# A change to a kernel

A Trainium2 kernel in Tile. Each change is traced through the code before it is run; then its result is given, and at the end why.

## The inputs

From the reference program:

~~~python
D_MODEL = 1024
BATCH = 1
SEQ = 1024
DEPTH = 1
N_META = 16
CHUNK = 64
META_PAD = (-N_META) % CHUNK
GLA_H = 4
GLA_DK = D_MODEL // 2 // GLA_H
GLA_DV = D_MODEL // GLA_H
GLA_LR = 16
GLA_TAU = 16.0
ML_H = 4
ML_DK = D_MODEL // 2 // ML_H
ML_DV = D_MODEL // ML_H
ML_CONV = 4
ML_F_BIAS = 3.0
D_FF = ((8 * D_MODEL // 3) + 127) // 128 * 128
FFN_CONV = 3
EPS = 1e-6
GLA_QK = GLA_H * GLA_DK
GLA_V = GLA_H * GLA_DV
ML_QK = ML_H * ML_DK
ML_V = ML_H * ML_DV
IN_SIZES = (GLA_QK, GLA_QK, GLA_V, GLA_V, GLA_LR,
            ML_QK, ML_QK, ML_V, ML_V, ML_H, ML_H,
            D_MODEL, D_MODEL)
N_IN = sum(IN_SIZES)
kernel_name = 'hybrid_gla_mlstm_convffn_meta'
_drawn_inputs = setup_inputs
def setup_inputs(seed: int = 0) -> dict:
    key = jax.random.key(seed)
    ks = jax.random.split(key, 24)
    nrm = lambda k, shape, s: jax.random.normal(k, shape, jnp.float32) * s
    f_off = sum(IN_SIZES[:10])
    b_in = nrm(ks[4], (DEPTH, N_IN), 0.02)
    b_in = b_in.at[:, f_off:f_off + ML_H].add(ML_F_BIAS)
    return {
        'x': jax.random.normal(ks[0], (BATCH, SEQ, D_MODEL), jnp.float32),
        'meta': nrm(ks[1], (N_META, D_MODEL), 1.0),
        'norm_mix': 1.0 + nrm(ks[2], (DEPTH, D_MODEL), 0.02),
        'w_in': nrm(ks[3], (DEPTH, D_MODEL, N_IN), D_MODEL ** -0.5),
        'b_in': b_in,
        'gla_w_gate': nrm(ks[5], (DEPTH, GLA_LR, GLA_QK), GLA_LR ** -0.5),
        'gla_b_gate': nrm(ks[6], (DEPTH, GLA_QK), 0.02),
        'gla_norm': 1.0 + nrm(ks[7], (DEPTH, GLA_DV), 0.02),
        'ml_conv_w': nrm(ks[8], (DEPTH, ML_CONV, 2 * ML_QK), ML_CONV ** -0.5),
        'ml_conv_b': nrm(ks[9], (DEPTH, 2 * ML_QK), 0.02),
        'ml_norm': 1.0 + nrm(ks[10], (DEPTH, ML_V), 0.02),
        'w_branch_gla': nrm(ks[11], (DEPTH, GLA_V, D_MODEL), GLA_V ** -0.5),
        'w_branch_ml': nrm(ks[12], (DEPTH, ML_V, D_MODEL), ML_V ** -0.5),
        'w_out': nrm(ks[13], (DEPTH, D_MODEL, D_MODEL), D_MODEL ** -0.5),
        'norm_ffn': 1.0 + nrm(ks[14], (DEPTH, D_MODEL), 0.02),
        'ffn_w_up': nrm(ks[15], (DEPTH, D_MODEL, 2 * D_FF), D_MODEL ** -0.5),
        'ffn_conv_w': nrm(ks[16], (DEPTH, FFN_CONV, 2 * D_FF), FFN_CONV ** -0.5),
        'ffn_conv_b': nrm(ks[17], (DEPTH, 2 * D_FF), 0.02),
        'ffn_w_down': nrm(ks[18], (DEPTH, D_FF, D_MODEL), D_FF ** -0.5),
        'norm_final': 1.0 + nrm(ks[19], (D_MODEL,), 0.02),
    }
def setup_inputs(seed=0):
    import zlib
    import numpy as np
    out = dict(_drawn_inputs(seed))
    spreads = {}
    factors = {'norm_mix': 3.16,
     'gla_b_gate': 8.0,
     'gla_norm': 8.0,
     'ml_conv_b': 64.0,
     'ml_norm': 64.0,
     'norm_ffn': 11.501,
     'ffn_conv_b': 11.531,
     'norm_final': 8.065}
    for name, (base, spread) in spreads.items():
        noise = np.random.default_rng([zlib.crc32(name.encode()), seed]).standard_normal(out[name].shape)
        drawn = base * np.exp(spread * noise) if base else spread * noise
        out[name] = __import__('jax').numpy.asarray(drawn.astype(out[name].dtype))
    for name, factor in factors.items():
        out[name] = (out[name] * factor).astype(out[name].dtype)
    return out
~~~

## The kernel

This version passes the check below. Parts that the changes do not touch are left out, as marked.

~~~python
from contextlib import ExitStack, nullcontext
from itertools import islice
import concourse.bass as bass
import concourse.tile as tile
from concourse import mybir
from concourse._compat import with_exitstack
from concourse.masks import make_identity
F32 = mybir.dt.float32
F32R = mybir.dt.float32r
U8 = mybir.dt.uint8
AF = mybir.ActivationFunctionType
OP = mybir.AluOpType
PSUM = bass.MemoryType.PSUM
DRAM = bass.MemoryType.DRAM
P = 128
D = 1024
NM = 16
SEQ = 1024
T = NM + SEQ
NK = D // P
NP = SEQ + 2
# ... lines 22 to 26 left out
NJ = FF // P
# ... lines 28 to 37 left out
def hybrid_kernel(ctx, tc, x, meta, norm_mix, w_in, b_in, gla_w_gate, gla_b_gate, gla_norm,
# ... lines 39 to 52 left out
    wp = wctx.enter_context(tc.tile_pool(name="wp", bufs=3))
# ... lines 54 to 107 left out
    def prep(src, shape, name):
        if name == "gk1":
            raw = hd.tile([P, T], F32, name="wr_" + name, tag="raw", bufs=1)[:, :NK * P].rearrange(
                "p (k n) -> p k n", n=P)
        else:
            raw = wp.tile(shape, F32, name="wr_" + name, tag="wr", bufs=2)
        nc.sync.dma_start(raw, src)
        wH = wp.tile(shape, F32R, name="wH_" + name, tag="wH")
        wL = wp.tile(shape, F32R, name="wL_" + name, tag="wL")
        with tc.issue_after(held[0]) if held else nullcontext():
            copied[:] = [nc.scalar.activation(wH, raw, AF.Copy).ins]
            parted[:] = [nc.vector.tensor_tensor(wL, raw, wH.bitcast(F32), OP.subtract).ins]
        return wH, wL
# ... lines 121 to 123 left out
    def prep_small():
        raw = wp.tile([P, T], F32, name="wr_lr", tag="gst", bufs=1)[:, :NK * 24].rearrange("p (k n) -> p k n", k=NK)
        at = 0
        for p0, off, n in SMALL:
            nc.sync.dma_start(raw[:, :, at:at + n], w_in[:, off:off + n].rearrange("(k p) n -> p k n", p=P))
            h = lr2[:, :, p0:p0 + n]
            nc.scalar.activation(h, raw[:, :, at:at + n], AF.Copy)
            nc.vector.tensor_tensor(lr2[:, :, 64 + p0:64 + p0 + n], raw[:, :, at:at + n], h.bitcast(F32), OP.subtract)
            at += n
    def small_proj():
        U.get(uk["lr"])
# ... lines 135 to 137 left out
        for t0, n in TH_ALL:
            pt = ps.tile([P, 512], F32, name=f"plr{t0}", tag="pj", bufs=3)
            for k in range(NK):
                first, both = (xL, 64), (xH, P)
                for j, (x, m) in enumerate((both, first) if k < NK - 1 else (first, both)):
# ... lines 143 to 153 left out
    def pack():
        lrs, K = decay_in[0], NM + 1
        nc.gpsimd.memset(wgp.bitcast(F32), 0.0)
        src = lrs[64:64 + K, :3 * P]
        for p0 in (0, 32):
            nc.scalar.activation(wgp[p0:p0 + K], src, AF.Copy)
        nc.vector.tensor_tensor(wgp[64:64 + K], src, wgp[0:K].bitcast(F32), OP.subtract)
# ... lines 161 to 165 left out
    class Units:
# ... lines 167 to 171 left out
        def get(self, u, ahead=2):
            while self.done <= min(u + ahead, len(self.specs) - 1):
                with hp(PRI_W if self.done > 2 else 1):
                    spec = self.specs[self.done]
                    self.got[self.done] = prep(*spec) if spec else prep_small()
                self.done += 1
            return self.got[u]
    PRI_W, PRI_E, PRI_Q, PRI_D, PRI_N = 2500, 2500, 600, 600, 400
    U = Units()
    def proj_cm(u, thirds, base, evac, bank=None):
        wH, wL = U.get(u, 1 if u > 2 else 0)
        for at, (t0, n) in enumerate(thirds):
            if u > 2 and at == 1:
                U.get(u, 2)
            pt = bank(t0) if bank else ps.tile([P, 512], F32, name=f"pj{u}_{t0}", tag="pj", bufs=3)
            pairs = ((wH, xH), (wH, xL), (wL, xH))
            steps = [(k, pair) for k in range(NK) for pair in pairs]
            if u < 3 and t0 == 0:
                steps = [(k, pair) for pair in pairs for k in range(NK)]
            for i, (k, (a, b)) in enumerate(steps):
# ... lines 192 to 207 left out
    def proj_v(us, bB, vt, vm):
        U.get(us[0])
        U.get(us[1], 1)
        S = []
        for j in range(2):
            pt = ps.tile([P, 512], F32, name=f"pv{us[j]}_t", tag="pj", bufs=3)
            i = 0
            for k in range(NK):
                wH, wL = (w[:, k % 4, P * j:P * (j + 1)] for w in U.got[us[k // 4]])
                for a, b in ((wH, xH), (wL, xH), (wH, xL)):
# ... lines 218 to 242 left out
        for c in range(2, NC):
# ... lines 244 to 246 left out
            for k in range(NK):
                wH, wL = U.got[us[k // 4]]
                for a, b in ((xH, wH), (xH, wL), (xL, wH)):
# ... lines 250 to 259 left out
    def u_cm(w, n0, name):
        return U.add(wsrc(w, 0, NK, n0, P), [P, NK, P], name)
    def u_v(n0, name):
        return [U.add(wsrc(w_in, 4 * g, 4, n0, DV), [P, 4, DV], f"{name}{g}") for g in range(2)]
    uk, uq, uv, ugb = {}, {}, {}, {}
    TAIL, COVER, END = (0, 1, 2), (3, 4), (7,)
    def head_units(s):
# ... lines 267 to 270 left out
        if s == 0:
            uk[1] = u_cm(w_in, O_GK + P, "gk1")
            uk["lr"] = U.add()
# ... lines 274 to 286 left out
        small.append((dst, bass.AP(tensor=ap.tensor, offset=ap.offset + off, ap=[[P, n], [1, P]])))
# ... lines 288 to 368 left out
    def turn_x(i):
        c0 = NM + P * (i - 1)
        for g in range(2):
# ... lines 372 to 375 left out
            with hp(40):
                h4 = xH[:, 4 * g:4 * g + 4, c0:c0 + P]
                rounded = nc.scalar.activation(h4, tp, AF.Copy)
                l4 = xL[:, 4 * g:4 * g + 4, c0:c0 + P]
# ... lines 380 to 392 left out
        pt = ps.tile([P, P], F32, name=f"idle{name}", tag="ot", bufs=2)
        for _ in range(n):
# ... lines 395 to 401 left out
        r1s, _ = stat_x(1)
# ... lines 403 to 417 left out
    with tc.issue_after(loads[1]), tc.issue_after(squared[0]), tc.issue_after(rest[0]):
        U.get(0, 0)
        weighed = parted[0]
    hold(rounded.ins)
    with tc.issue_after(loads[1]), tc.issue_after(rest[0]):
        U.get(1, 0)
# ... lines 424 to 427 left out
    with tc.issue_after(weighed):
# ... lines 429 to 433 left out
        with tc.issue_after(loads[3]), tc.issue_after(squared[0]), tc.issue_after(sized[0]):
            U.get(2, 0)
# ... lines 436 to 446 left out
    with tc.issue_after(last.ins):
# ... lines 448 to 457 left out
        for i, b in enumerate((16, 8, 4, 2, 1)):
            mf = mfs[:, P * (i + 1):P * (i + 2)]
            nb = P // (2 * b)
            for odd in range(2):
                half = mf[:, 64 * odd:64 * odd + 64].rearrange("p (n w) -> p n w", w=b)
                for base, sg in (((P - 1) * odd, -1), (b - 1 - (P - 1) * odd, 1)):
                    masked = nc.gpsimd.affine_select(out=half, in_=half, compare_op=OP.is_ge, fill=0.0, base=base,
# ... lines 465 to 467 left out
    def keep_masks():
        nc.vector.tensor_copy(flip, mfs[:, :P])
        for i, b in enumerate((16, 8, 4, 2, 1)):
# ... lines 471 to 483 left out
    def key_query_proj(s):
        h = s % 4
        hh = heads.setdefault(s, {})
        if s < 4:
# ... lines 488 to 491 left out
            if s == 0:
# ... lines 493 to 497 left out
                for i, _ in enumerate(small_proj()):
# ... lines 499 to 539 left out
    def merge_gate_b(j, bank=None, st=None):
        if st is None:
            st = wp.tile([P, T], F32, name=f"gb{j}", tag="gst", bufs=1)
        yield from proj_cm(ugb[j], TH_POST, T0, lambda p, t0, n: nc.scalar.activation(
            st[:, t0:t0 + n], p, AF.Copy), bank)
        nc.scalar.dma_start(gsc["b"][j], st[:, :NP])
    tsc = [dram.tile([4, P, 4, n], F32, name=f"tsc{n}") for n in (258, 256)]
    def token_sums(k, queue):
# ... lines 548 to 550 left out
        def whole(dst, i, c0):
            nc.gpsimd.tensor_tensor(dst, xH[:, i, c0:c0 + 514].bitcast(F32), xL[:, i, c0:c0 + 514].bitcast(F32), OP.add)
# ... lines 553 to 563 left out
        for i, src in enumerate((b[0], b[1], a[1], a[0])):
            for p in range(2):
                stored = queue.dma_start(tsc[p][i, :, k], src[:, 258 * p:258 * p + 258 - 2 * p])
# ... lines 567 to 569 left out
    half = [(m, c) for m in range(NP2) for c in range(2)]
    def half_load(pool, tag, w=256):
        m, c = half.pop(0)
        if w == 256:
            t = pool.tile([P, T], F32, name=f"ts{m}{c}", tag=tag, bufs=1)[:, :D] if pool else tag
        else:
            c //= w
            t = pool.tile([P, 4 * w], F32, name=f"tq{m}{c}", tag=tag, bufs=1)
        t = t.rearrange("p (i n) -> p i n", i=4)
        for k in range(2):
            nc.gpsimd.dma_start(t[:, 2 * k:2 * k + 2], w_dn[P * (2 * m + k):P * (2 * m + k + 1), :].rearrange(
                "p (i n) -> p i n", i=2)[:, :, w * c:w * c + w])
        return t, m, c, w
    def half_sums(t, m, c, w):
        for o, a, b in ((0, 1, 0), (1, 3, 1), (3, 3, 0), (2, 2, 3)):
            nc.gpsimd.tensor_tensor(t[:, o], t[:, a], t[:, b], OP.subtract)
        for i in range(2):
            nc.gpsimd.dma_start(tdn[i][m][:, :, w * c:w * c + w], t[:, 2 * i:2 * i + 2])
    raw_s = hd.tile([P, T], F32R, name="raw_s", tag="raw", bufs=1)
# ... lines 589 to 640 left out
        for _ in range(5):
# ... lines 642 to 656 left out
    def post(s, oraw, om, sc):
        h = s % 4
        g = "g" if s < 4 else "m"
        after = rooted[0]
# ... lines 661 to 668 left out
        for _ in range({3: 2, 6: 3}.get(s, 3)):
            yield
        dst = osc[g][2 * h:2 * h + 2].rearrange("t (q i) n -> i (t q) n", i=32)
        for j in range(2):
# ... lines 673 to 677 left out
            if 4 <= s < 6:
                if j == 0:
                    with tc.issue_after(after.ins):
                        t = half_load(wp, "gst")
                else:
                    half_sums(*t)
# ... lines 684 to 690 left out
    def stacked(dst, src):
        for p0 in (0, 32):
            nc.scalar.activation(dst[p0:p0 + NM], src, AF.Copy)
        nc.vector.tensor_tensor(dst[64:64 + NM], src, dst[:NM].bitcast(F32), OP.subtract)
    def state(name):
        return hd.tile([P, DV + 1], F32, name=name, tag="S", bufs=4)
    def first_decay():
# ... lines 698 to 709 left out
        half = NM + SEQ // 2
        with hp(PRI_E), tc.issue_after(exped.ins), tc.issue_after(lowest.ins):
            for c in (slice(0, half), slice(half, T)):
# ... lines 713 to 715 left out
    def decay(s):
# ... lines 717 to 723 left out
        if s == 3:
            for i, p0 in enumerate((32, 64)):
# ... lines 726 to 728 left out
        for pt, t0, n in pre:
# ... lines 730 to 738 left out
    def gla(s):
# ... lines 740 to 749 left out
        def split_raw(name, raw=raws[0]):
            t = wtile(name, F32R)
            h, l = t[:, :512], t[:, 512:SEQ]
            nc.scalar.activation(h, raw, AF.Copy)
            split_.append(nc.vector.tensor_tensor(l, raw, h.bitcast(F32), OP.subtract).ins)
            return h, l
        def column_sums(pt, hl):
            for i, x in enumerate(hl):
# ... lines 758 to 800 left out
        def level(b, after=None):
# ... lines 802 to 810 left out
            src = [lv(t, b)[:, :, 0, :] for t in (kv, bcv)]
            if b < 32:
                e = pk[:, :512].rearrange("p (i n h w) -> p i n h w", n=64 // b, h=2, w=b)
                pe = [e[:, :, :, 0, :], e[:, :, ::-1, 1, ::-1]]
                src = [[t.rearrange("p (i c n h w) -> p i c n h w", c=2, n=64 // b, h=2, w=b)[:, :, c, :, 0, :]
                        for c in range(2)] for t in (kv, bcv)]
            else:
                pe, src = [pe], [[t] for t in src]
            early = list(zip(pe, *src))
# ... lines 820 to 825 left out
            for eng, (e, k, _) in zip((nc.gpsimd, nc.vector), early):
                eng.tensor_tensor(e, e, k, OP.mult)
# ... lines 828 to 834 left out
        for b in (1, 2, 4, 8, 16, 32, 64):
            if len(made) > (2 if s == 0 else 1):
                c, pk = made.pop(0)
# ... lines 838 to 842 left out
        if len(made) > 2:
            c, pk = made.pop(0)
# ... lines 845 to 852 left out
        c, pk = made.pop(0)
# ... lines 854 to 858 left out
        (_, pk), = made
# ... lines 860 to 949 left out
    def mlstm(s):
# ... lines 951 to 960 left out
        MB = hd.tile([P, T], F32, name=f"MB{s}", tag="raw", bufs=1)
# ... lines 962 to 1069 left out
    def step(gens):
        if gens:
            try:
                next(gens[0])
            except StopIteration:
                gens.pop(0)
# ... lines 1076 to 1084 left out
        for _ in gen:
# ... lines 1086 to 1104 left out
    def product(out, a, b, n, start, stop):
        for k in range(4):
            for j, (x, y) in enumerate(((a[0], b[0]), (a[0], b[1]), (a[1], b[0]))):
# ... lines 1108 to 1110 left out
    def piece(pool, name, p, us_, u2, A, B):
        n = (W0, W1)[p]
        V, X, Y, Z = (pool.tile([P, 512], F32, name=f"{b}{name}_{p}", tag=f"{b}{p}") for b in "VXYZ")
# ... lines 1114 to 1132 left out
        with hp(PRI_E):
            evicted["U"] = nc.scalar.activation(u2, X[:, :n], AF.Copy).ins
# ... lines 1135 to 1138 left out
        prod(Z, "A22", "T4", False, True)
# ... lines 1140 to 1144 left out
    gs = gs_ctx.enter_context(tc.tile_pool(name="gs", bufs=1, side="right", reuse_waits="tile"))
# ... lines 1146 to 1153 left out
    def gate_weights(q):
        rg, ru = (gs.tile([P, NK, P], F32, name=f"gw{i}{q}", tag="wr3") if (2 * q + i) % 3 == 2 else
                  wp.tile([P, NK, P], F32, name=f"gw{i}{q}", tag="wr", bufs=2) for i in range(2))
        for r, g in ((rg, GATES[2 * q]), (ru, GATES[2 * q + 1])):
            nc.sync.dma_start(r, wsrc(w_in, 0, NK, g[0], P))
        def split(src, h, l):
            nc.scalar.activation(h, src, AF.Copy)
            nc.vector.tensor_tensor(l, src, h.bitcast(F32), OP.subtract)
# ... lines 1162 to 1171 left out
        split(rg, *t)
# ... lines 1173 to 1175 left out
        nc.vector.tensor_tensor(s3, rg[:, 0:4], ru[:, 0:4], OP.subtract)
        nc.vector.tensor_tensor(ru[:, 0:4], ru[:, 0:4], ru[:, 4:8], OP.add)
        a["S1"], a["S3"] = halves(place("SA"))
        split(ru[:, 0:4], *a["S1"])
        split(s3, *a["S3"])
        yield
        nc.vector.tensor_tensor(rg[:, 0:4], ru[:, 0:4], rg[:, 0:4], OP.subtract)
        nc.vector.tensor_tensor(rg[:, 4:8], rg[:, 4:8], rg[:, 0:4], OP.subtract)
        t = place("SB")
        split(rg, *t)
        a["S2"], a["S4"] = halves(t)
        yield
        t = gs.tile([P, NK, P], F32R, name=f"gA22{q}", tag="A22")
        a["A22"] = t[:, 0:4], t[:, 4:8]
        split(ru[:, 4:8], *a["A22"])
# ... lines 1191 to 1198 left out
    def token_blocks():
# ... lines 1200 to 1205 left out
        for p, c in enumerate((slice(0, W0), slice(W0, 514))):
# ... lines 1207 to 1214 left out
    def gate_block(name, p):
        c0, n = W0 * p, (W0, W1)[p]
        if name[0] == "T":
            return [t[:, :, c0:c0 + n] for t in TB[int(name[1]) - 1]]
        k0, c0 = 4 * int(name[1]) - 4, c0 + T0 + 512 * int(name[2]) - 512
        return [t[:, k0:k0 + 4, c0:c0 + n] for t in (xH, xL)]
# ... lines 1221 to 1224 left out
        _, _, _, g, j = GATES[2 * q + i]
# ... lines 1226 to 1228 left out
    def gate_finish(q):
        for i, u in enumerate(gu.pop(q)):
# ... lines 1231 to 1249 left out
    def gate_bank(name):
        return lambda t0: psG.tile([P, 512], F32, name=f"{name}_{t0}", tag=cover.pop(0))
# ... lines 1252 to 1254 left out
        for _ in range(3):
            weights_step(0)
    for i, j in enumerate(COVER):
# ... lines 1258 to 1260 left out
    for q in range(NG):
        gu[q] = [row(f"gu0{q}", "u0", 2),
                 first_row if q == 1 else row(f"gu1{q}", "o1" if q % 2 else "u1")]
        for p in range(2):
            g = piece(psG, f"g{q}", p, gu[q], u2, WP[q], gate_block)
            next(g)
            for again in (True, False):
                if p == 1:
                    with nullcontext() if q else tc.issue_after(opening["Z"]):
                        weights_step(q + 1)
                if again:
                    next(g)
            last = (q, p) == (NG - 1, 1)
            if behind_ and not last:
                next(behind_)
            if p == 0:
                weights_step(q)
                if q:
                    gate_finish(q - 1)
                    weights_step(q + 1)
                else:
                    with tc.issue_after(evicted["V"]), tc.issue_after(evicted["X"]):
                        token_splits(1, (0, 2))
            next(g)
            if last:
                next(behind_)
            if p == 0 and q == 0:
                opening = dict(evicted)
                with tc.issue_after(evicted["U"]), tc.issue_after(evicted["Z"]):
                    token_splits(1, (1, 3))
# ... lines 1291 to 1297 stand in the diff
        ugb[j] = u_cm(w_in, O_GB + P * j, f"gb{j}")
    gate_finish(NG - 1)
    gs_ctx.close()
    mix_ctx = ctx.enter_context(ExitStack())
    r2_ctx = ctx.enter_context(ExitStack())
    r2 = r2_ctx.enter_context(tc.tile_pool(name="r2", bufs=1, side="right", reuse_waits="tile"))
    psF = ctx.enter_context(tc.tile_pool(name="psF", bufs=1, space=PSUM, reuse_waits="tile"))
    ubg = [[u_cm(w_bg, P * j, f"bg{hf}{j}") for j in range(NK)] for hf in range(2)]
    def bank(name, tag):
        return psF.tile([P, 512], F32, name=name, tag=tag)
    def part(h, l):
        x = nc.scalar.activation(h, l.bitcast(F32), AF.Copy)
        nc.vector.tensor_tensor(l, l.bitcast(F32), h.bitcast(F32), OP.subtract)
        return x
    og = {}
    def load_half(hf, groups):
        og[hf] = [], []
        k0 = 0
        for h, l in groups:
            n = h.shape[1]
            c = slice(514 * hf, 514 * hf + h.shape[2])
            last = nc.sync.dma_start(l.bitcast(F32), otd["g"][k0:k0 + n, :, c].rearrange("k p c -> p k c"))
            x = part(h, l)
            k0 += n
            for k in range(n):
                og[hf][0].append(h[:, k])
                og[hf][1].append(l[:, k])
        return last, x
    yg = []
    def merge_tile(j):
        yg.append(r2.tile([P, T], F32, name=f"yg{j}", tag=f"Y{j}")[:, :NP])
        nc.gpsimd.dma_start(yg[j], gsc["a"][j])
    merge_tile(0)
    first_half = [r2.tile([P, NK, 514], F32R, name=f"og{p}0", tag=f"O{p}1") for p in "HL"]
    loaded, split = load_half(0, [[x[:, k:k + 2] for x in first_half] for k in range(0, NK, 2)])
    for j in END:
        wH, wL = U.get(ugb[j], 0)
        pts = [bank(f"pe{j}_{i}", tag) for i, tag in enumerate(("V1", "X1", "Y1"))]
        gb = r2.tile([P, T], F32, name=f"gb{j}", tag="hn", bufs=1)[:, :NP]
        for pt, (t0, n) in zip(pts, TH_POST):
            for k in range(NK):
                for i, (a, b) in enumerate(((wH, xH), (wH, xL), (wL, xH))):
                    nc.tensor.matmul(pt[:, :n], a[:, k, :], b[:, k, T0 + t0:T0 + t0 + n],
                                     start=(k == 0 and i == 0), stop=(k == NK - 1 and i == 2))
        with tc.issue_after(split.ins):
            for pt, (t0, n) in zip(pts, TH_POST):
                nc.scalar.activation(gb[:, t0:t0 + n], pt[:, :n], AF.Copy)
        nc.scalar.dma_start(gsc["b"][j], gb)
    r1_ctx.close()
    r1b_ctx = ctx.enter_context(ExitStack())
    r1b = r1b_ctx.enter_context(tc.tile_pool(name="r1b", bufs=1, reuse_waits="tile"))
    hold(evicted["U"])
    U.get(ubg[0][0], 1)
# ... lines 1351 to 1371 stand in the diff
        return queue.dma_start(dst.bitcast(F32), otd["m"][k0:k0 + 4, :, c0:c0 + (W0, W1)[p]].rearrange("k p c -> p k c"))
    def om_first(p, pool, tags):
        n = (W0, W1)[p]
        h, l = (pool.tile([P, 16, n], F32R, name=f"om{x}{p}a", tag=tag) for x, tag in zip("HL", tags))
        for i, name in enumerate(("B21", "B11", "T1", "T3")):
            OB[name, p] = h[:, 4 * i:4 * i + 4], l[:, 4 * i:4 * i + 4]
        for name, src in (("T1", "B12"), ("T3", "B22"), ("B11", "B11"), ("B21", "B21")):
            om_raw(OB[name, p][1], src, p)
    def om_sums(p):
        n = (W0, W1)[p]
        tags = (wp, "gst"), (r2, "hn")
        a, b = (pool.tile([P, T], F32, name=f"o{x}{p}", tag=tag, bufs=1)[:, :4 * n].rearrange("p (k n) -> p k n", n=n)
                for x, (pool, tag) in zip("ab", tags))
        b11, b21, b12, b22 = (OB[x, p][1].bitcast(F32) for x in ("B11", "B21", "T1", "T3"))
        def parts_of(name, src):
            h, l = OB[name, p]
            nc.scalar.activation(h, src, AF.Copy)
            nc.vector.tensor_tensor(l, src, h.bitcast(F32), OP.subtract)
        nc.vector.tensor_tensor(a, b22, b12, OP.subtract)
        nc.vector.tensor_tensor(b, a, b11, OP.add)
        nc.sync.dma_start(omt[p][0], b)
        parts_of("T3", a)
        nc.vector.tensor_tensor(a, b21, b, OP.subtract)
        nc.sync.dma_start(omt[p][1], a)
        part(*OB["B21", p])
# ... lines 1397 to 1399 left out
    def om_rest(p, pool, tags):
        n = (W0, W1)[p]
        h, l = (pool.tile([P, 12 if tag == "gL6" else 16, n], F32R, name=f"om{x}{p}b", tag=tag) for x, tag in zip("HL", tags))
        for i, name in enumerate(("T2", "B22", "T4")):
# ... lines 1404 to 1412 left out
    def bm_weights(q):
        rg, ru = (wp.tile([P, NK, P], F32, name=f"bw{i}{q}", tag="wr", bufs=2) for i in range(2))
        for i, r in enumerate((rg, ru)):
            nc.sync.dma_start(r, wsrc(w_bm, 0, NK, 512 * i + P * q, P))
        def split(src, h, l):
            nc.scalar.activation(h, src, AF.Copy)
            nc.vector.tensor_tensor(l, src, h.bitcast(F32), OP.subtract)
# ... lines 1420 to 1425 left out
            return [(t[0][:, 4 * i:4 * i + 4], t[1][:, 4 * i:4 * i + 4]) for i in range(2)]
        a = WB_[q] = {}
        t = place("A1")
        split(rg, *t)
        a["A11"], a["A12"] = halves(t)
        yield
        nc.vector.tensor_tensor(s3, rg[:, 0:4], ru[:, 0:4], OP.subtract)
        nc.vector.tensor_tensor(ru[:, 0:4], ru[:, 0:4], ru[:, 4:8], OP.add)
        a["S1"], a["S3"] = halves(place("SA"))
        split(ru[:, 0:4], *a["S1"])
        split(s3, *a["S3"])
        yield
        late = nc.gpsimd if q else nc.vector
        late.tensor_tensor(rg[:, 0:4], ru[:, 0:4], rg[:, 0:4], OP.subtract)
        late.tensor_tensor(rg[:, 4:8], rg[:, 4:8], rg[:, 0:4], OP.subtract)
        t = place("SB")
        split(rg, *t)
        a["S2"], a["S4"] = halves(t)
        yield
        a["A22"] = [rest_of[1][0][:, 512 * i:512 * i + 512].rearrange("p (k n) -> p k n", n=P) for i in range(2)]
        split(ru[:, 4:8], *a["A22"])
        yield
    NQ = NK // 2
    bsteps = [bm_weights(q) for q in range(NQ)]
    def bm_step(q):
# ... lines 1451 to 1461 stand in the diff
                load_half(1, [(h[:, 0:3], l[:, 0:3]), (h[:, 3:6], l[:, 3:6]), (h[:, 6:8], l2)])
                om_first(0, r2, ("OH0", "OL0"))
        if j == 3:
            with tc.issue_after(parted[0]), tc.issue_after(copied[0]):
                om_sums(0)
        if j == 5:
            om_first(1, r1b, ("aH", "aL"))
# ... lines 1469 to 1475 stand in the diff
            for name in ("T2", "B22", "T4"):
                part(*OB[name, 0])
        if j == 2:
            with tc.issue_after(parted[0]), tc.issue_after(copied[0]):
                om_sums(1)
        if j > 5:
            bm_step(0)
    bm_step(0)
    ub = r2.tile([P, T], F32, name="bu", tag="hn", bufs=1)[:, :4 * W0].rearrange("p (a b) -> p a b", b=W0)
    sb0 = wp.tile([P, T], F32, name="sb0", tag="gst", bufs=1)[:, :4 * W0].rearrange("p (h j n) -> p h j n", h=2, j=2)
    yH, yL = ([None, None] for _ in "HL")
    om_rest(1, r1b, ("gH", "gL6"))
    for name in ("T2", "B22", "T4"):
        part(*OB[name, 1])
    sbs = [sb0, r1b.tile([P, 2, 2, 256], F32, name="sb1", tag="gL2")]
    def bm_dst(p):
        n = (W0, W1)[p]
        return ub[:, 0, :n], ub[:, 1, :n], ub[:, 2, :256], ub[:, 3, :256]
    def bm_gates(q, p):
        n, s = (W0, W1)[p], sbs[p]
        for h in range(2):
            c0 = 512 * h + W0 * p
            nc.sync.dma_start(s[:, h, :, :n], gsc["b"][q:q + 5:4, :, c0:c0 + n].rearrange("j p c -> p j c"))
        for j in range(2):
            nc.scalar.activation(s[:, :, j, :n], s[:, :, j, :n], AF.Sigmoid, bias=cc(C_GB + q + 4 * j))
    def bm_finish(q, p, which):
        n = (W0, W1)[p]
        last = q == NQ - 1
        for i in which:
# ... lines 1505 to 1508 left out
            y = yg[q + 4 * j][:, 512 * h + W0 * p + n - w:512 * h + W0 * p + n]
            nc.vector.tensor_tensor(u, u, z, OP.mult)
            (nc.vector if last else nc.gpsimd).tensor_tensor(y, u, y, OP.add)
    def y_split(j, i, whole=True):
        y = yg[j]
        if i:
            spans = [(y[:, 2:NP].rearrange("p (h q w) -> p h q w", h=2, q=2)[:, :, 1, :], slice(0, 2), slice(0, 256))]
        elif whole:
# ... lines 1517 to 1556 left out
                    for j in (3, 7):
                        y_split(j, 0, False)
    uo = [[[U.add(wsrc(w_o, 4 * g, 4, DV * n, DV), [P, 4, DV], f"wo{i}{n}{g}") for g in range(2)]
           for n in range(4)] for i in range(2)]
    y_place(1)
    r1b_ctx.close()
    rb = mix_ctx.enter_context(tc.tile_pool(name="rb", bufs=1, reuse_waits="tile"))
    hacc = [None] * (NC + 1)
    for t in (0, 1, 5, 2, 6, 3, 7, 4, 8):
        if t:
            y_split(t - 1, 1)
        a = r2.tile([P, T], F32, name=f"h{t}", tag=f"Y{t - 1}") if t else rb.tile([P, T], F32, name="h0", tag="T12")
        if t == 0:
            nc.sync.dma_start(a[:2, :D], meta[T0:NM, :])
        else:
            nc.gpsimd.dma_start(a[:, :D], x[P * (t - 1):P * t, :])
        hacc[t] = a
    gffn = wp.tile([P, T], F32, name="gffn", tag="gst", bufs=1)[:, :D]
    nc.sync.dma_start(gffn, rowb(norm_ffn, 0, D))
    hsc = dram.tile([NC, P, D], F32, name="hsc")
    hss = const.tile([P, NC + 1, 4], F32, name="hss")
    nc.vector.memset(hss, 0.0)
    def second_piece():
        for p in "HL":
            Bt[p, 1] = r2.tile([P, 16, W1], F32R, name=f"B{p}1t", tag=f"O{p}0")
            t = r2.tile([P, 16, W1], F32R, name=f"B{p}1r", tag=f"O{p}1")
# ... lines 1583 to 1589 stand in the diff
    Br, Bt = {}, {}
    for p in "HL":
        t = rb.tile([P, 28, W0], F32R, name=f"B{p}0", tag=f"B{p}0")
        Br[p, 0], Bt[p, 0] = t[:, :12, :], t[:, 12:, :]
    halo = const.tile([P, NK, 2], F32, name="halo")
    hT = {}
    parts = []
    def norm2a(t):
        n = 2 if t == 0 else P
        if t:
            nc.sync.dma_start(hsc[t - 1], hacc[t][:, :D])
        ss = const.tile([P, 1], F32, name=f"hs{t}", tag="hs", bufs=2)
        nc.vector.tensor_reduce(ss, hss[:, t, :], mybir.AxisListType.X, OP.add)
        v = const.tile([P, 1], F32, name=f"hv{t}", tag="hv", bufs=2)
        nc.vector.tensor_scalar(v, ss, 1.0 / D, EPS, OP.mult, OP.add)
        rs = const.tile([P, 1], F32, name=f"hr{t}", tag="hr", bufs=2)
        nc.gpsimd.tensor_tensor(rs, v, mhalf, OP.pow)
        hn = r2.tile([P, T], F32, name=f"hn{t}", tag="hn", bufs=1)[:, :D]
        nc.vector.scalar_tensor_tensor(hn[:n], hacc[t][:n, :D], rs[:n], gffn[:n], OP.mult, OP.mult)
        return hn
    def norm2b(t, hn):
        n = 2 if t == 0 else P
        if t:
            hT[t] = r2.tile([P, NK, 130], F32, name=f"hT{t}", tag=f"Y{t - 1}")
            if t == 1:
                nc.vector.tensor_copy(hT[1][:, :, 0:2], halo)
# ... lines 1616 to 1622 left out
            dst = hT[t][:, 4 * g:4 * g + 4, 2:130] if t else halo[:, 4 * g:4 * g + 4, :]
            nc.scalar.activation(dst, tp[:, :, :n], AF.Copy)
    def combos(i):
        p, c0 = i // 2, 128 * (i % 2) + (2 if i == 1 else 0)
        o, w = (0, 130) if i == 0 else (2, 128)
        A, B = hT[1 + i][:, :, o:130], hT[5 + i][:, :, o:130]
        t12, t34 = (rb.tile([P, 8, 130], F32, name=f"T{g}_{i}", tag=f"T{g}")[:, :, :w] for g in (12, 34))
        def block(dst, r0, n, src):
            h = dst["H", p][:, r0:r0 + n, c0:c0 + w]
            nc.scalar.activation(h, src, AF.Copy)
            x = nc.vector.tensor_tensor(dst["L", p][:, r0:r0 + n, c0:c0 + w], src, h.bitcast(F32), OP.subtract)
            parts.append(x)
        if p:
            block(Br, 0, 8, A)
        nc.vector.tensor_tensor(t12[:, 0:4], B[:, 0:4], A[:, 0:4], OP.subtract)
        nc.vector.tensor_tensor(t12[:, 4:8], B[:, 4:8], t12[:, 0:4], OP.subtract)
        nc.vector.tensor_tensor(t34[:, 0:4], B[:, 4:8], B[:, 0:4], OP.subtract)
        nc.vector.tensor_tensor(t34[:, 4:8], A[:, 4:8], t12[:, 4:8], OP.subtract)
        jobs = ((Br, 0, 8, A), (Br, 8, 4, B[:, 4:8]), (Bt, 0, 8, t12), (Bt, 8, 8, t34))
        if i == 2:
            jobs = jobs[1:]
        if i == 3:
            jobs = ((Bt, 0, 4, t12[:, 0:4]), (Bt, 8, 4, t34[:, 0:4]), (Bt, 4, 4, t12[:, 4:8]),
                    (Br, 8, 4, B[:, 4:8]), (Bt, 12, 4, t34[:, 4:8]))
        for job in jobs:
# ... lines 1648 to 1653 stand in the diff
        nc.sync.dma_start(rg, wsrc(w_up, 0, NK, P * q, P))
        ru = wp.tile([P, NK, P], F32, name=f"ru{q}", tag="wr", bufs=2)
        nc.sync.dma_start(ru, wsrc(w_up, 0, NK, FF + P * q, P))
        sa = r2.tile([P, NK, P], F32, name=f"SA{q}", tag="Y0")
# ... lines 1658 to 1664 stand in the diff
            if nth % 4 == 0:
                h, l = spare["H"], spare["L"]
            else:
                h, l = (wp.tile([P, NK, P], F32R, name=f"{p}{name}_{q}", tag="w" + p) for p in "HL")
            split(src, h, l)
            return [(h[:, 4 * i:4 * i + 4], l[:, 4 * i:4 * i + 4]) for i in range(2)]
        a = PAIRS[q] = {}
        a["A11"], a["A12"] = two(rg, "A1")
        yield
        nc.vector.tensor_tensor(sa[:, 0:4], ru[:, 0:4], ru[:, 4:8], OP.add)
        nc.vector.tensor_tensor(sa[:, 4:8], rg[:, 0:4], ru[:, 0:4], OP.subtract)
# ... lines 1676 to 1689 stand in the diff
    def up_block(name, p):
        src, r0 = BLOCK[name]
        return [src[x, p][:, r0:r0 + 4] for x in "HL"]
    adr = [dram.tile([NP2, 2, P, n, 256], F32, name=f"adr{i}") for i, n in enumerate((4, 3))]
    even = []
    def up_piece(q, p):
        if p == 0:
            us[q] = [r2.tile([P, T], F32, name=f"ug{q}", tag="Y5"), r2.tile([P, T], F32, name=f"uu{q}", tag="Y2")] \
                if q % 2 == 0 else [rb.tile([P, T], F32, name=f"u{i}{q}", tag=f"T{g}") for i, g in enumerate((12, 34))]
        return piece(psF, f"u{q}", p, us[q], spare["u2"], PAIRS[q], up_block)
    def gate_pair(q):
        cv = []
        for i, (u, tag) in enumerate(zip(us[q], ("Y6", "Y3"))):
            jj = q + NJ * i
            y = r2.tile([P, T], F32, name=f"cv{q}_{i}", tag=tag)[:, :SEQ]
            nc.scalar.activation(y, u[:, 2:NP], AF.Identity, bias=fc[:, 3, jj:jj + 1], scale=fc[:, 2, jj:jj + 1])
            for j in (1, 0):
                nc.vector.scalar_tensor_tensor(y, u[:, j:SEQ + j], fc[:, j, jj:jj + 1], y, OP.mult, OP.add)
            cv.append(y)
        g, u_ = cv
        nc.scalar.activation(g, g, AF.Silu)
        a = r2.tile([P, T], F32, name=f"a{q}", tag="hn" if q % 2 else "Y7", bufs=1)[:, :SEQ]
        nc.vector.tensor_tensor(a, g, u_, OP.mult)
        m = q // 2
        eng = nc.sync if q < NJ - 1 else nc.gpsimd
        def store(ph, i, src):
            eng.dma_start(adr[ph][m][:, :, i, :].rearrange("r p c -> p r c"), src.rearrange("p (r c) -> p r c", r=2))
# ... lines 1717 to 1720 left out
        e = even.pop()
# ... lines 1722 to 1727 left out
        for ph, i, src in ((0, 1, a[:, :512]), (1, 2, a[:, 512:]), (0, 2, s1), (0, 3, s3), (1, 0, s2), (1, 1, s4)):
            store(ph, i, src)
    hn = []
    def spare_row():
        t = wp.tile([P, T], F32, name="u2raw", tag="gst", bufs=1)
        spare["u2"] = t[:, :2 * W0].rearrange("p (a b) -> p a b", b=W0)
        spare["raw"] = t[:, 2 * W0:2 * W0 + 512].rearrange("p (k n) -> p k n", n=P)
    def second_norm():
        u, a = hn.pop(0)
# ... lines 1737 to 1741 left out
    def out_product(pt, t, us_, ks, n):
        pc, hf, t0 = (t - 1) % 4 // 2, (t - 1) // 4, 128 * ((t - 1) % 2)
        at = slice(t0 + 2 - 2 * pc, t0 + 2 - 2 * pc + P)
        for k in ks:
            wH, wL = U.got[us_[k // 4]]
            yh, yl = yH[pc][:, k, hf, at], yL[pc][:, k, hf, at]
            for i, (a, b) in enumerate(((yh, wH), (yh, wL), (yl, wH))):
                nc.tensor.matmul(pt[:, :DV], a, b[:, k % 4, :],
                                 start=(k == 0 and i == 0), stop=(k == NK - 1 and i == 2))
    def first_product(pt, j, us_, ks):
        for k in ks:
            wH, wL = (w[:, k % 4, P * j:P * (j + 1)] for w in U.got[us_[k // 4]])
            yh, yl = yH[0][:, k, 0], yL[0][:, k, 0]
            for i, (a, b) in enumerate(((wH, yh), (wL, yh), (wH, yl))):
# ... lines 1756 to 1761 left out
        pt, p0 = po_bank(n, 1, "Y0"), po_bank(n, 0, "Z0")
# ... lines 1763 to 1779 left out
    first_rows = rb.tile([P, T], F32, name="first_rows", tag="T34")[:, :516]
    for n in range(4):
        us_ = uo[0][n]
        for u in us_:
            U.get(u)
        c0, c1, p5, p6 = (po_bank(n, t, tag) for t, tag in (("c0", "X1"), ("c1", "V0"), (5, "X0"), (6, "V1")))
        low, high = range(NK // 2), range(NK // 2, NK)
        for ks in ((0, 4, 1, 5), (2, 6, 3), (7,)) if n == 0 else [range(NK)]:
            for j, pt in enumerate((c0, c1)):
# ... lines 1789 to 1814 left out
    for n in range(4):
        for u in uo[1][n]:
            U.get(u)
        for it, t in enumerate([3, 7, 4, 8]):
# ... lines 1819 to 1821 left out
            elif it == 2:
                pts = [po_bank(n, x, tag) for x, tag in ((4, "Y0"), (8, "Z0"))]
                for ks in (low, high):
                    out_product(pts[0], 4, uo[1][n], ks, n)
                    if ks == low:
                        out_product(pts[1], 8, uo[1][n], ks, n)
                pt = pts[0]
            else:
                pt = pts[1]
# ... lines 1831 to 1842 left out
        for _ in range(3):
            prep_step(0)
    spare_row()
    prep_step(0)
    half[:] = [(m, 128 * i + 256 * c) for m, c in half for i in range(2)]
    quarter = []
    behind = None
    for q in range(NJ):
        for p in range(2):
            g = up_piece(q, p)
            if q == 0 and p == 0:
                next(g)
                second_norm()
                next(g)
                next(g)
                second_norm()
                next(g)
                with tc.issue_after(parts[-1].ins):
                    prep_step(1)
                continue
            next(g)
            if p == 1:
                prep_step(q + 1)
            next(g)
            if p == 1:
                prep_step(q + 1)
            last = (q, p) == (NJ - 1, 1)
# ... lines 1870 to 1882 stand in the diff
            behind = g
    next(behind)
    PHASES = ((("V", 1, (0, 1)), ("X", 0, (0, 0)), ("Y", 2, (1, 0)), ("Z", 3, (1, 1))),
              (("X", 0, (0, 1)), ("Y", 1, (1, 0)), ("Z", 2, (0, 0))))
    seq = [(r, ph, m) for r in range(2) for ph in range(2) for m in range(NP2)]
    KEPT = (NP2 - 2, NP2 - 1)
    at = seq.index((1, 0, 0))
    seq[at:at + NP2] = [(1, 0, m) for m in KEPT + tuple(m for m in range(NP2) if m not in KEPT)]
    class Places:
        def __init__(self, rows_):
            self.wH, self.wL, (self.aH, self.aL) = rows_[0:2], rows_[2:4], rows_[4:6]
    queued = []
    def transfer(dst, s):
        with tc.issue_after(queued[0].ins) if queued else nullcontext():
            queued[:] = [nc.sync.dma_start(dst, s)]
    def fill(i, pl, weights=True, amid=None):
        r, ph, m = seq[i]
        jobs = []
        if weights:
            j, raw = (0, 1)[ph], raw_tile(i)
            n = (1024, 512)[ph]
            if ph:
                transfer(raw[:, :n], w_dn[P * (2 * m + 1):P * (2 * m + 2), 512:1024])
            else:
                transfer(raw.rearrange("p (k n) -> p k n", k=2), wsrc(w_dn, 2 * m, 2, 0, 512))
            jobs.append((pl.wH[j], pl.wL[j], raw, n, None))
            j = 1 - j
            jobs.append((pl.wH[j], pl.wL[j], pl.wL[j].bitcast(F32), 1024, tdn[ph][m].rearrange("p j c -> p (j c)")))
        jobs.append((pl.aH, pl.aL, pl.aL.bitcast(F32), (1024, 768)[ph], adr[ph][m][r].rearrange("p j c -> p (j c)")))
        for at, (h, l, raw, n, s) in enumerate(jobs):
            if amid and at == len(jobs) - 1:
                amid()
            h, l, raw = h[:, :n], l[:, :n], raw[:, :n]
            if s is not None:
                transfer(raw, s)
            nc.scalar.activation(h, raw, AF.Copy)
            filled[i] = nc.vector.tensor_tensor(l, raw, h.bitcast(F32), OP.subtract).ins
# ... lines 1920 to 1924 left out
    def down(i, j, which="VXYZ", c=slice(0, 512)):
# ... lines 1926 to 1928 left out
        for b, ai, (wt, wn) in PHASES[ph]:
# ... lines 1930 to 1932 left out
            wH, wL = (x[wt][:, 512 * wn:512 * wn + 512] for x in (pl.wH, pl.wL))
            for k, (p, q) in enumerate(((aH, wH), (aH, wL), (aL, wH))):
# ... lines 1935 to 1937 left out
    for i, (r, ph, m) in enumerate(seq):
# ... lines 1939 to 1943 left out
    def wtiles(i, tags):
        return [wp.tile([P, D], F32R, name=f"dw{i}{n}", tag=tag, bufs=2 if tag == "wr" else None)
                for n, tag in enumerate(tags)]
    def row6(t):
        return Places([t[:, k, :] for k in range(6)])
    def raw_tile(i):
        if i < 6 or i % 2 == 0:
            return wp.tile([P, D], F32, name=f"rd{i}", tag="wr", bufs=2)
        return rb.tile([P, T], F32, name=f"rd{i}", tag="T12" if i % 4 == 1 else "T34")[:, :D]
    def home_first(i):
        y = [r2.tile([P, T], F32R, name=f"dy{k}", tag=k, bufs=1 if k == "hn" else None)[:, :D]
             for k in ("Y0", "Y4", "hn", "Y5")]
        h, l = wtiles(i, ("wH", "wL"))
        return Places([y[0], y[1], l, y[2], h, y[3]])
    def home_weights(i):
        return Places(wtiles(i, ("wH", "wL") * 3))
    def home_blocks(p):
        return lambda i: row6(rb.tile([P, 6, D], F32R, name=f"db{i}", tag=f"B{p}0"))
    ring = [home_first, home_blocks("H"), home_blocks("L")]
    with hp(PRI_D):
        for i in range(FIRST):
            used[i] = ring[i](i)
            with tc.issue_after(evicted["U"]) if i == 0 else nullcontext():
# ... lines 1967 to 1989 left out
    def add(acc, h, bank):
        nc.vector.tensor_tensor(acc[:, h], bank, acc[:, h], OP.add)
# ... lines 1992 to 1997 left out
    def finish(r, j):
        acc = acc_of(r, j)
        end = (r, j) == (1, 1)
        if end:
            f0 = rb.tile([P, T], F32, name="f0", tag="T12")[:, :D]
# ... lines 2003 to 2005 left out
        def root(i, cols=None):
            v = const.tile([P, 1], F32, name=f"fv{r}{j}{i}", tag="hv", bufs=2)
            nc.vector.tensor_scalar(v, ss[i][:, i:i + 1], 1.0 / D, EPS, OP.mult, OP.add)
            for c in cols or [1 - i]:
# ... lines 2010 to 2023 left out
        with hp(400 if j == 0 else 200):
# ... lines 2025 to 2036 left out
            elif r:
                scaled(0)
            if end:
                for c, q in zip((0, 2), QUARTERS):
# ... lines 2041 to 2065 left out
    def ahead(i):
        nonlocal fetched
        while fetched < min(i + 1 + AHEAD, len(seq)):
            r, ph, m = seq[fetched]
            with hp(PRI_F):
                pl = ring[0](fetched)
                again = (r, ph) == (1, 0) and m in KEPT
                if again:
                    pl.wH, pl.wL = kept[m]
# ... lines 2075 to 2078 left out
                if (r, ph) == (0, 0) and m in KEPT:
                    kept[m] = pl.wH, pl.wL
                    back.append(ring.pop(0))
                else:
                    ring.append(ring.pop(0))
# ... lines 2084 to 2121 left out
def kernel(**inputs):
# ... lines 2123 to 2129 left out
    for name in _INS:
        a = _np.ascontiguousarray(inputs[name])
        arrays[f"in_{name}_dram"] = a
        args.append(nc.dram_tensor(f"in_{name}_dram", a.shape, _mybir.dt.from_np(a.dtype), kind="ExternalInput").ap())
    for i, (shape, dtype) in enumerate(_OUTS):
        dt = _mybir.dt.from_np(_np.dtype(dtype))
        args.append(nc.dram_tensor(f"out_{i}_dram", shape, dt, kind="ExternalOutput").ap())
# ... lines 2137 to 2140 left out
~~~

## The check

Each version is built for the chip and then run in the instruction-level simulator with its race detector on. The run must end, and the outputs must be finite and agree with the reference within bounds. A version can fail by a data race, a semaphore race, a deadlock, NaN or inf, wrong values, a read of memory that it has not written, or a refusal by the build. The simulator fills memory that was never written with NaN and refuses most reads of bytes that still belong to an earlier tile. Tile gives a tile its slot at its first write; tiles of one tag take their slots in the order in which the code first writes them, while other ready work may be reordered; a deadlock over slots is found when the kernel is built.

## Change 1, to the kernel above

~~~diff
--- before.py
+++ after.py
@@ -1291,7 +1291,7 @@
                     weights_step(1)
             behind_ = g
         if q >= NK:
-            for _ in range((2, 1, 1, 1, 0)[q - NK]):
+            for _ in range((2, 2, 1, 1, 0)[q - NK]):
                 half_sums(*half_load(gs, "o0"))
     next(behind_)
     for j in END:
@@ -1351,21 +1351,23 @@
     hold(split.ins)
     U.get(ubg[0][0], 2)
     hold()
-    def bg_tile(hf, j, kouter):
-        wH, wL = U.get(ubg[hf][j])
+    def bg_tiles(hf, js, kouter):
+        ws = [U.get(ubg[hf][j]) for j in js]
         tags = ("V0", "X0"), ("Y0", "Z0"), ("V1", "X1"), ("Y1", "Z1")
-        pts = [bank(f"bg{hf}{j}_{i}", tag) for i, tag in enumerate(tags[j % 4])]
+        pts = [[bank(f"bg{hf}{j}_{i}", tag) for i, tag in enumerate(tags[j % 4])] for j in js]
         cols = ((0, W0), (W0, 256)) if hf == 0 else ((0, 256), (256, 256))
-        for k, i in [(k, i) for k in range(NK) for i in range(2)] if kouter else \
-                    [(k, i) for i in range(2) for k in range(NK)]:
+        steps = [(k, t, i) for t in range(len(js)) for i in range(2) for k in range(NK)]
+        for k, t, i in sorted(steps, key=lambda s: s[0]) if kouter else steps:
             c0, n = cols[i]
+            wH, wL = ws[t]
             for x, (a, b) in enumerate(((wH, og[hf][0]), (wH, og[hf][1]), (wL, og[hf][0]))):
-                nc.tensor.matmul(pts[i][:, :n], a[:, k, :], b[k][:, c0:c0 + n],
+                nc.tensor.matmul(pts[t][i][:, :n], a[:, k, :], b[k][:, c0:c0 + n],
                                  start=(k == 0 and x == 0), stop=(k == NK - 1 and x == 2))
         with hp(PRI_E):
-            for pt, (c0, n) in zip(pts, cols):
-                z = yg[j][:, 514 * hf + c0:514 * hf + c0 + n]
-                nc.vector.tensor_tensor(z, pt[:, :n], z, OP.mult)
+            for t, j in enumerate(js):
+                for pt, (c0, n) in zip(pts[t], cols):
+                    z = yg[j][:, 514 * hf + c0:514 * hf + c0 + n]
+                    nc.vector.tensor_tensor(z, pt[:, :n], z, OP.mult)
     OB, rest_of, omt = {}, {}, [dram.tile([2, P, 4, n], F32, name=f"omt{n}") for n in (W0, W1)]
     def om_raw(dst, name, p, queue=nc.sync):
         k0, c0 = 4 * int(name[1]) - 4, 512 * int(name[2]) - 512 + W0 * p
@@ -1451,11 +1453,14 @@
         if q < NQ:
             next(bsteps[q])
     for j in range(NK):
-        for i in ((1, 2, 3, 4), (), (), (5,), (6,), (7,), (), ())[j]:
-            merge_tile(i)
+        if j < NK - 1:
+            merge_tile(j + 1)
         opened = nc.scalar.activation(yg[j], yg[j], AF.Sigmoid, bias=cc(C_GA + j))
-        bg_tile(0, j, j < 1)
         if j == 1:
+            bg_tiles(0, (0, 1), True)
+        elif j:
+            bg_tiles(0, (j,), False)
+        if j == 2:
             with tc.issue_after(opened.ins), tc.issue_after(loaded.ins):
                 h = r1b.tile([P, NK, 512], F32R, name="ogH1", tag="gH")
                 l, l2 = (r1b.tile([P, n, 512], F32R, name=f"ogL1{n}", tag=f"gL{n}") for n in (6, 2))
@@ -1469,7 +1474,7 @@
     s3 = r1b.tile([P, 4, P], F32, name="bS3", tag="S3")
     u2 = r1b.tile([P, W0], F32, name="bu2", tag="u2")[:, None, :].to_broadcast([P, 2, W0])
     for j in range(NK):
-        bg_tile(1, j, False)
+        bg_tiles(1, (j,), False)
         if j == 0:
             om_rest(0, r2, ("OH1", "OL1"))
         if j == 1:
@@ -1583,7 +1588,7 @@
             Br[p, 1] = t[:, :12, :]
             spare[p] = t[:, 12:, :].rearrange("p a (b n) -> p (a b) n", n=P)
     spare_block = rb.tile([P, 28 * W0], F32, name="spare_block", tag="BH0")
-    hz = [half_load(None, spare_block[:, 1024 * i:1024 * i + 1024]) for i in range(5)]
+    hz = [half_load(None, spare_block[:, 1024 * i:1024 * i + 1024]) for i in range(4)]
     for z in hz:
         half_sums(*z)
     spare = {}
@@ -1648,6 +1653,7 @@
             block(*job)
     nth = 0
     PAIRS = {}
+    lately = []
     def prep_pair(q):
         late = nc.gpsimd if q > 1 else nc.vector
         rg = wp.tile([P, NK, P], F32, name=f"rg{q}", tag="wr", bufs=2)
@@ -1658,7 +1664,7 @@
         sb = r2.tile([P, NK, P], F32, name=f"SB{q}", tag="Y4")
         def split(src, h, l, eng=nc.vector):
             nc.scalar.activation(h, src, AF.Copy)
-            eng.tensor_tensor(l, src, h.bitcast(F32), OP.subtract)
+            return eng.tensor_tensor(l, src, h.bitcast(F32), OP.subtract)
         def two(src, name):
             nonlocal nth
             nth += 1
@@ -1676,14 +1682,14 @@
         a["S1"], a["S3"] = two(sa, "SA")
         yield
         late.tensor_tensor(sb[:, 0:4], sa[:, 0:4], rg[:, 0:4], OP.subtract)
-        late.tensor_tensor(sb[:, 4:8], rg[:, 4:8], sb[:, 0:4], OP.subtract)
+        lately[:] = [late.tensor_tensor(sb[:, 4:8], rg[:, 4:8], sb[:, 0:4], OP.subtract).ins]
         a["S2"], a["S4"] = two(sb, "SB")
         yield
         raw = spare["raw"]
         nc.sync.dma_start(raw, wsrc(w_up, 4, 4, FF + P * q, P))
         t = r2.tile([P, NK, P], F32R, name=f"A22_{q}", tag="Y1")
         a["A22"] = t[:, 0:4], t[:, 4:8]
-        split(raw, *a["A22"], late)
+        lately[:] = [split(raw, *a["A22"], late).ins]
         yield
     us = {}
     BLOCK = {"B11": (Br, 0), "B21": (Br, 4), "B22": (Br, 8), "T1": (Bt, 0), "T2": (Bt, 4), "T3": (Bt, 8), "T4": (Bt, 12)}
@@ -1870,13 +1876,15 @@
             if behind and not last:
                 next(behind)
             if p == 1 and quarter:
-                half_sums(*quarter.pop())
+                with tc.issue_after(lately[0]):
+                    half_sums(*quarter.pop())
             if p == 0:
                 prep_step(q)
+                if half and q > 1:
+                    with tc.issue_after(lately[0]):
+                        quarter.append(half_load(rb, "quarter", P))
                 gate_pair(q - 1)
                 prep_step(q + 1)
-                if half:
-                    quarter.append(half_load(rb, "quarter", P))
             next(g)
             if last:
                 next(behind)
~~~

### Trace

1. Diff in order.
- `(2, 2, 1, 1, 0)[q - NK]`: one more `half_load(gs, "o0")` at q = 9.
- `bg_tile` becomes `bg_tiles(hf, js, kouter)`: several column tiles interleaved by k, psF tags V0, X0, Y0, Z0, and weight slots wH/wL.
- First merge loop: `merge_tile(j + 1)` each trip, tiles 0 and 1 multiplied together at j = 1, and the `load_half(1, ...)`/`om_first(0, ...)` block moves from j = 1 to j = 2.
- Second merge loop: one-element `js`.
- `hz` takes 4 pieces of `spare_block` instead of 5.
- `lately` records an instruction of `prep_pair`; `split` returns its subtract.
- Quarter loads start at q = 2, precede `gate_pair`, and sit with the sums behind `lately[0]`.

2. Work count: is every piece of `half` still consumed? FF is 2816, so NJ = 22 and NP2 = 11; `half` has 22 entries. The printed consumers before were 2 in `post` (s = 4, 5), 5 in the gate loop and 5 in `hz`, leaving 10 halves, or 20 quarters. Now they are 2 + 6 + 4 = 12, again leaving 20 quarters. The up loop skips (0, 0) by `continue` and now needs `q > 1`: q = 2..21 gives 20 trips, exactly enough. The last load at (21, 0) is popped at (21, 1) by `half_sums(*quarter.pop())`, since that statement depends only on p and `quarter`. All tdn blocks are written before the later `fill` code reads them, and tdn is a Tile DRAM tile, so the reads carry dependencies. The coverage is exact.

3. Extra gate-loop piece: at q = 9 two loads share one-buffer tag "o0". Each is followed by its `half_sums` before the next load is written, so the slot is freed by readers already emitted. q = 8 already runs two in the same form. The POOL operands are SBUF slices, so the bar on PSUM operands for GpSimd does not touch them.

4. `hz`: slices 0..4095 of a 7224-float tile (28*258). The unwritten remainder is not read through `spare_block` in the printed lines; the following BH0 tile is a new tile with its own writes. No stale read here.

5. Merge tiles: `merge_tile(0)` stands before the loop. Trip j = 0 loads yg[1], j = 1 loads yg[2], j = 6 loads yg[7], and j = 7 loads nothing. The sigmoid at j reads yg[j], loaded one trip earlier. At j = 1, `bg_tiles(0, (0, 1), True)` multiplies yg[0] and yg[1], both already through their sigmoid. At j = 2 the product uses yg[2]. Every gate is opened exactly once before its product.

6. PSUM: for js = (0, 1), `tags[j % 4]` gives V0, X0 and Y0, Z0, four separate banks. The stable sort by k gives per k: (0,0), (0,1), (1,0), (1,1). Does an interleaved `start` clear another group's bits? The Trainium skill's PSUM page says the clear covers the whole 2 KiB bank and the quadrants written; each `[P, 512]` F32 tile is one bank, with one group in it. Start falls at k = 0, x = 0 and stop at k = 7, x = 2 for each. At k = 3 the four groups only add. Widths are 258 and 256 at most, within a bank. j = 2 uses V1, X1; these were used by END and its reads of those banks are tracked. j = 4 returns to V0, X0 after the eviction. No bank is open twice.

7. Weight slots: wp has 3 buffers for wH and wL. Earlier `U.get(ubg[0][0], 1)` and `U.get(ubg[0][0], 2)` make units u, u+1, u+2. Now `ws = [U.get(ubg[hf][j]) for j in js]` calls `U.get(u+1)` with ahead 2, so unit u+3 is written before the code of unit u's matmuls. Can this lock? Unit u+3's first write waits for the slot of u, whose last readers are the matmuls of `bg_tiles(0, (0, 1), True)`. Those matmuls need og half 0, wH/wL of u and u+1, and banks; none needs u+3. The tag order puts u+3 after u+2, already written. Only ready work is scheduled past the stalled copy, so the sigmoids on ScalarE and evictions on VectorE are not held by it. `hold()` has cleared the held edge before this point as far as its use shows; its body is left out. At j = 2 `U.get(u+2)` makes u+4, taking u+1's slot, freed by the same matmul block. The chain closes without a cycle.

8. Does the raw buffer add one? Raw "wr" has 2 slots; u+3 takes the one of u+1, read by that unit's copy and subtract, which wait for the raw load and the wH/wL slots of u+1 and need nothing from u+3. Free.

9. Moved block at j = 2: `opened` is the sigmoid of yg[2], on ScalarE; `loaded` is a sync DMA. Both precede the block, so the added edges point forward. `om_first(0, ...)` fills `OB` at j = 2 and `om_sums(0)` reads it at j = 3. og[1] is set before the second loop's `bg_tiles(1, (j,), False)`. `om_rest(0, r2, ("OH1", "OL1"))` at second-loop j = 0 reuses the first_half tags, whose last readers are half-0 matmuls emitted earlier. Names and slots hold.

10. `lately`: is it filled before use? `prep_pair(0)` is advanced three times by `prep_step(0)` in the loop before, setting it at the SB step. The first use is (2, 0). `issue_after` takes `.ins`, and both assignments store `.ins`; `split` now returns the instruction.

11. Can the new edges make a cycle? At (q, 0), `prep_step(q)` runs the A22 step of pair q, so `lately[0]` is its subtract on POOL for q > 1; the quarter load follows it. That subtract needs `spare["raw"]` and the Y1 slot, freed by pair q-1's matmuls already emitted in piece (q-1, 1). At (q, 1) two `prep_step(q + 1)` calls reach the SB step, so the sums follow the SB subtract of pair q+1, which needs tag Y4 and `rg`. None reads the quarter tile or tdn. At q = 21, no further pair exists; the last recorded one stays, as the prep_step guard `if q < NQ`-style line for this loop is left out. The one-buffer "quarter" slot is released by sums at (q, 1) before the load at (q+1, 0). Middle trip q = 10 is the same. No cycle.

12. Moving the load before `gate_pair(q - 1)` changes only the queue position; the two touch different tiles and DRAM tensors (w_dn against adr).

13. Weighing: counts, names, banks and gates agree on every printed line. The riskiest new access is the write of unit u+3 into u's wH/wL slots before u's matmul code; it is closed because those matmuls depend on nothing from u+3 and stay ready. The forecast is a pass, with a small remainder for an unforeseen slot deadlock.

Verdict before the run: it passes the check (chance of passing: 86 in 100).

### Result

The version passed the check.

## Why change 1 passed

A near version produced NaN or inf:

~~~text
NonfiniteError: tdn0_428 has 32768 nan elements, 25%
~~~

From that version to this one:

~~~diff
--- before.py
+++ after.py
@@ -1589,5 +1589,5 @@
             spare[p] = t[:, 12:, :].rearrange("p a (b n) -> p (a b) n", n=P)
     spare_block = rb.tile([P, 28 * W0], F32, name="spare_block", tag="BH0")
-    hz = [half_load(None, spare_block[:, 1024 * i:1024 * i + 1024]) for i in range(3)]
+    hz = [half_load(None, spare_block[:, 1024 * i:1024 * i + 1024]) for i in range(4)]
     for z in hz:
         half_sums(*z)
@@ -1654,4 +1654,5 @@
     nth = 0
     PAIRS = {}
+    lately = []
     def prep_pair(q):
         late = nc.gpsimd if q > 1 else nc.vector
@@ -1664,5 +1665,5 @@
         def split(src, h, l, eng=nc.vector):
             nc.scalar.activation(h, src, AF.Copy)
-            eng.tensor_tensor(l, src, h.bitcast(F32), OP.subtract)
+            return eng.tensor_tensor(l, src, h.bitcast(F32), OP.subtract)
         def two(src, name):
             nonlocal nth
@@ -1682,5 +1683,5 @@
         yield
         late.tensor_tensor(sb[:, 0:4], sa[:, 0:4], rg[:, 0:4], OP.subtract)
-        late.tensor_tensor(sb[:, 4:8], rg[:, 4:8], sb[:, 0:4], OP.subtract)
+        lately[:] = [late.tensor_tensor(sb[:, 4:8], rg[:, 4:8], sb[:, 0:4], OP.subtract).ins]
         a["S2"], a["S4"] = two(sb, "SB")
         yield
@@ -1689,5 +1690,5 @@
         t = r2.tile([P, NK, P], F32R, name=f"A22_{q}", tag="Y1")
         a["A22"] = t[:, 0:4], t[:, 4:8]
-        split(raw, *a["A22"], late)
+        lately[:] = [split(raw, *a["A22"], late).ins]
         yield
     us = {}
@@ -1876,11 +1877,13 @@
                 next(behind)
             if p == 1 and quarter:
-                half_sums(*quarter.pop())
+                with tc.issue_after(lately[0]):
+                    half_sums(*quarter.pop())
             if p == 0:
                 prep_step(q)
+                if half and q > 1:
+                    with tc.issue_after(lately[0]):
+                        quarter.append(half_load(rb, "quarter", P))
                 gate_pair(q - 1)
                 prep_step(q + 1)
-                if half:
-                    quarter.append(half_load(rb, "quarter", P))
             next(g)
             if last:
~~~

The rule is arithmetic in the code: every entry of `half` must reach `half_sums`, because only `half_sums` writes `tdn`, which `fill` later reads. Nothing in the build checks that the list is empty.

FF is 2816, so NJ is 22, NP2 is 11 and `half` holds 22 entries. `post` takes 2 (s = 4, 5), the gate loop `(2, 2, 1, 1, 0)` takes 6, and `hz` with `range(4)` takes 4. That leaves 10 halves, which become 20 quarters. The line `if half and q > 1:` loads at q = 2 to 21, which is 20 trips. None remains.

The near version has `range(3)`, so 11 halves are taken and 11 remain, or 22 quarters. Its `if half:` loads at q = 1 to 21, because `continue` skips (0, 0). That is 21 trips, so one quarter is never loaded.

The message matches in size. One quarter store covers 128 partitions x 2 x 128 = 32768 elements, and 25% makes the block 131072 = 128 x 2 x 512, one `tdn[i][m]`. The fourth `hz` piece is what prevents this. The `lately` edges alone would not: starting at q = 2 with `range(3)` would leave two quarters over.

On a chip. No chip run of this version is shown, and a pass in the simulator leaves that open.

The trace in hindsight. The forecast was right. Step 2 decided it: 2 + 6 + 4 = 12 halves, 10 left, 20 quarters against 20 trips, all confirmed on recount. 

Step 13 named the reuse of u's wH/wL slots by unit u+3 as the riskiest access, whereas the count of step 2 has no margin (20 quarters, 20 trips), and the near run shows what one leftover quarter does. The pass settles the doubts of steps 7, 8 and 11 about slot cycles. Step 7 rested on the unprinted body of `hold`, and step 11 on the unprinted `prep_step`.

To carry over. When a change moves pieces of a shared work list between consumers, or alters a loop's first trip, count the entries against all consuming trips, including units that are split and trips skipped by `continue`. A leftover entry is a part of a DRAM block that is read but never written.
